# A change to a kernel

A Trainium2 kernel in raw Bass. Each change is traced through the code before it is run; then its result is given, and at the end why.

## The inputs

From the reference program:

~~~python
D_MODEL = 1024
BATCH = 1
SEQ = 2048
DEPTH = 1
GRID_W = 64
HEAD_DIM = 64
N_Q_HEADS = 8
N_KV_HEADS = 2
Q_PER_KV = N_Q_HEADS // N_KV_HEADS
ATTN_WIDTH = N_Q_HEADS * HEAD_DIM
KV_WIDTH = N_KV_HEADS * HEAD_DIM
N_FOURIER_GROUPS = 4
FOURIER_GROUP_DIM = 128
FOURIER_WIDTH = N_FOURIER_GROUPS * FOURIER_GROUP_DIM
IN_WIDTH = ATTN_WIDTH + 2 * KV_WIDTH + FOURIER_WIDTH + 2 * D_MODEL
ROPE_THETA = 10000.0
ROPE_PAIRS_PER_AXIS = HEAD_DIM // 4
Q_BLOCK = 128
D_FF = 2816
CONV_WIDTH = 3
NORM_EPS = 1e-6
kernel_name = "hybrid_gqa_fnet_convffn_block"
_drawn_inputs = setup_inputs
def setup_inputs(seed: int = 0) -> dict:
    key = jax.random.key(seed)
    ks = jax.random.split(key, 19)
    L = DEPTH
    def nrm(k, shape, scale):
        return jax.random.normal(k, shape, jnp.float32) * scale
    return {
        "x": nrm(ks[0], (BATCH, SEQ, D_MODEL), 1.0),
        "c": nrm(ks[1], (BATCH, D_MODEL), 1.0),
        "w_ada": nrm(ks[2], (L, D_MODEL, 6 * D_MODEL), 0.5 * D_MODEL ** -0.5),
        "b_ada": nrm(ks[3], (L, 6 * D_MODEL), 0.01),
        "mix_pre_g": 1.0 + nrm(ks[4], (L, D_MODEL), 0.02),
        "w_in": nrm(ks[5], (L, D_MODEL, IN_WIDTH), D_MODEL ** -0.5),
        "q_norm_g": 1.0 + nrm(ks[6], (L, HEAD_DIM), 0.02),
        "k_norm_g": 1.0 + nrm(ks[7], (L, HEAD_DIM), 0.02),
        "b_gate": nrm(ks[8], (L, 2 * D_MODEL), 0.01),
        "w_attn_branch": nrm(ks[9], (L, ATTN_WIDTH, D_MODEL), ATTN_WIDTH ** -0.5),
        "w_fourier_branch": nrm(ks[10], (L, FOURIER_WIDTH, D_MODEL), FOURIER_WIDTH ** -0.5),
        "w_out": nrm(ks[11], (L, D_MODEL, D_MODEL), D_MODEL ** -0.5),
        "mix_post_g": 1.0 + nrm(ks[12], (L, D_MODEL), 0.02),
        "ffn_pre_g": 1.0 + nrm(ks[13], (L, D_MODEL), 0.02),
        "w_up": nrm(ks[14], (L, D_MODEL, 2 * D_FF), D_MODEL ** -0.5),
        "conv_w": nrm(ks[15], (L, CONV_WIDTH, 2 * D_FF), CONV_WIDTH ** -0.5),
        "conv_b": nrm(ks[16], (L, 2 * D_FF), 0.01),
        "w_down": nrm(ks[17], (L, D_FF, D_MODEL), D_FF ** -0.5),
        "ffn_post_g": 1.0 + nrm(ks[18], (L, D_MODEL), 0.02),
    }
def setup_inputs(seed=0):
    import zlib
    import numpy as np
    out = dict(_drawn_inputs(seed))
    spreads = {}
    factors = {'b_ada': 3.787,
     'mix_pre_g': 8.0,
     'q_norm_g': 8.0,
     'k_norm_g': 8.0,
     'b_gate': 38.752,
     'mix_post_g': 8.0,
     'ffn_pre_g': 19.392,
     'conv_b': 40.302,
     'ffn_post_g': 33.136}
    for name, (base, spread) in spreads.items():
        noise = np.random.default_rng([zlib.crc32(name.encode()), seed]).standard_normal(out[name].shape)
        drawn = base * np.exp(spread * noise) if base else spread * noise
        out[name] = __import__('jax').numpy.asarray(drawn.astype(out[name].dtype))
    for name, factor in factors.items():
        out[name] = (out[name] * factor).astype(out[name].dtype)
    return out
~~~

## The kernel

This version passes the check below. Parts that the changes do not touch are left out, as marked.

~~~python
import math
from contextlib import ExitStack
import numpy as np
import concourse.bass as bass
from concourse import mybir
F32 = mybir.dt.float32
F32R = mybir.dt.float32r
ALU = mybir.AluOpType
ACT = mybir.ActivationFunctionType
AX = mybir.AxisListType
P = 128
D = 1024
S = 2048
KD = D // P
NT = S // P
BLK = 512
NB = S // BLK
HD = 64
NH = 8
NQC = NH * HD // P
NKV = 2
NG = 4
FW = NG * P
# ... lines 24 to 31 left out
class Res:
    def __init__(self, nc, tag):
        self.nc, self.tag, self.ctx, self.sem_nums = nc, tag, ExitStack(), []
# ... lines 35 to 38 left out
    def sb(self, name, shape, dt=F32):
        return self.ctx.enter_context(self.nc.sbuf_tensor(f"{self.tag}_{name}", shape, dt))
# ... lines 41 to 46 left out
    def ps(self, name, shape, dt=F32):
        return self.ctx.enter_context(self.nc.psum_tensor(f"{self.tag}_{name}", shape, dt))
    def sem(self, name):
        handle = self.ctx.enter_context(self.nc.semaphore(f"{self.tag}_{name}"))
        self.sem_nums.append(handle.num)
        return handle
# ... lines 53 to 56 left out
def product3(pe, out, w_hi, w_lo, x_hi, x_lo, first, last):
    pe.matmul(out, w_hi, x_hi, start=first, stop=False)
    pe.matmul(out, w_hi, x_lo, start=False, stop=False)
    return pe.matmul(out, w_lo, x_hi, start=False, stop=last)
class Ada:
    KINDS = ("shift", "scale", "gate")
# ... lines 63 to 73 stand in the diff
        self.col = r.sb("ada_col", [P, KD])
# ... lines 75 to 81 stand in the diff
        sp.dma_start(self.gains[:], self.pre_g).then_inc(self.s_small, 16)
    def load_first(self, sp, i, first, last):
        at = self.PARTS[i] * D
        for k in range(first, last, 2):
# ... lines 86 to 95 stand in the diff
        sp.dma_start(brow, self.b_ada[:, part * D:(part + 1) * D].broadcast_to([P, D])).then_inc(self.s_row[g], 16)
        sp.dma_start(row, self.post_g[j:j + 1, :].broadcast_to([P, D])).then_inc(self.s_row[g], 16)
    def store_row(self, sp, g):
# ... lines 99 to 121 stand in the diff
                m = pe.matmul(self.ps_row(self.GATES.index(i), n), self.ones[:], acc[:, n * BLK:(n + 1) * BLK],
                              start=True, stop=True)
        else:
            for k in range(KD):
                m = pe.matmul(self.ps_col[:, KD * i + k:KD * i + k + 1], acc[:, k * P:(k + 1) * P], self.ones[:, 0:1],
                              start=True, stop=True)
        m.then_inc(self.s_sum, 1)
# ... lines 129 to 135 stand in the diff
            dve.wait_ge(self.s_row[g], 32)
            for n in range(D // BLK):
                cols = slice(n * BLK, (n + 1) * BLK)
                ins = dve.tensor_tensor(brow[:, cols], self.ps_row(g, n), brow[:, cols], ALU.add)
            ins.then_inc(self.s_fin, 1)
            dve.wait_ge(self.s_fin, 2 * i + 1)
# ... lines 142 to 147 stand in the diff
        if kind == "scale":
            dve.wait_ge(self.s_fin, 2 * i + 1)
            dve.scalar_tensor_tensor(self.mod[:, 2 * j, :], self.col[:], 1.0, self.gains[:, j, :], ALU.add, ALU.mult)\
# ... lines 151 to 157 stand in the diff
    FB = 3
    NU = NB * KD
    SLOT = [0, 1, 2, 3, None, None, None, None, 4, 5, 0, 1, 2, 3, 4, 5]
    ON_DVE = (1, 3, 5, 7)
    with Res(nc, "first") as r:
        x = r.sb("x", [P, XS, D])
        w_hi, w_lo = (r.sb(n, [P, KD, FW], F32R) for n in ("w_hi", "w_lo"))
        w_ada = r.sb("w_ada", [P, 2, D])
        acc = r.sb("acc", [P, D])
# ... lines 167 to 170 left out
        ps = r.ps("ps", [P, RING, BLK])
        ps_f = r.ps("ps_f", [P, FB, FW])
        ps_col = r.ps("ps_col", [P, BLK])
        raw_hi, raw_lo = (nc.alloc_sbuf_tensor_at(f"first_raw_{n}", [P, KD, S], F32, offset=h_at + i * KD * S * 4)
                          for i, n in enumerate(("hi", "lo")))
        early = raw_lo[:].rearrange("p k (a d) -> p (k a) d", d=D)
# ... lines 177 to 195 stand in the diff
                return raw_hi[:, at:at + 2, 3 * BLK:4 * BLK]
            return x[:, SLOT[n], :].rearrange("p (c q) -> p c q", q=BLK)
        def tile_sem(n):
            return s_x1[n - TB] if SLOT[n] is None else s_x[SLOT[n]]
# ... lines 200 to 203 left out
        def staged(k):
            return w_st[k // 2][:, k % 2 * FW:(k % 2 + 1) * FW]
        with r.block() as block:
            @block.sync
            def _(sp):
                def load_x(first, last):
                    for n in range(first, last):
# ... lines 211 to 219 stand in the diff
                load_x(0, 4)
                ada.load_first(sp, 0, 4, 8)
                ada.load_small(sp)
                for i in range(KD // 2):
                    sp.dma_start(w_st[i].rearrange("p (k f) -> p k f", f=FW),
# ... lines 225 to 243 stand in the diff
                sp.wait_ge(s_st0, 16)
                for i in range(2):
# ... lines 246 to 252 stand in the diff
                        if n:
# ... lines 254 to 259 stand in the diff
                    cols = slice(b * BLK, (b + 1) * BLK)
# ... lines 261 to 266 stand in the diff
                        act.wait_ge(s_fd, ON_DVE.index(k) + 1)
                    act.activation(h_hi[:, k, cols], src, ACT.Identity, bias=shift, scale=scale).then_inc(s_hi, 1)
                def evict(t):
# ... lines 270 to 272 left out
                    act.activation(out[:, t % 2, :], ps_f[:, t % FB, :], ACT.Copy).then_inc(s_ev, 1)
                    act.wait_ge(s_ev, t + 1)
# ... lines 275 to 285 stand in the diff
                root(1)
                for b in range(NB):
# ... lines 288 to 294 left out
                    if b + 1 < NB:
# ... lines 296 to 309 stand in the diff
                    for j in range(TB):
                        at = tile(TB * b + j)
                        dve.tensor_scalar(at, at, stat(b, 3)[:, j:j + 1], None, ALU.mult).then_inc(s_xn, 1)
                def full(k):
                    dve.wait_ge(s_tr, k + 1)
                    dve.tensor_scalar(raw_lo[:, k, 0:BLK], ps[:, k % RING, :], ada.mod[:, 0, k:k + 1],
                                      ada.mod[:, 1, k:k + 1], ALU.mult, ALU.add).then_inc(s_fd, 1)
                def low(b, k):
                    cols = slice(b * BLK, (b + 1) * BLK)
                    dve.wait_ge(s_hi, KD * b + k + 1)
                    if b == 0 and k in ON_DVE:
                        dve.wait_ge(s_fd, ON_DVE.index(k) + 1)
                    dve.tensor_tensor(h_lo[:, k, cols], raw_lo[:, k, cols], h_hi[:, k, cols], ALU.subtract).then_inc(s_lo, 1)
                step = 0
                def later(many):
                    nonlocal step
# ... lines 326 to 344 stand in the diff
                ada.finish(dve, 0)
                for k in range(KD):
                    ada.accumulate(dve, 1, k)
                ada.finish(dve, 1)
                for k in range(0, KD, 2):
                    dve.wait_ge(ada.s_fin, 4)
# ... lines 351 to 368 stand in the diff
                    n = KD * b + k
                    if k == 0:
                        pe.wait_ge(s_xn, TB * (b + 1))
                    if n >= RING:
                        pe.wait_ge(s_hi, n - RING + 1)
                    for j in range(TB):
                        m = pe.transpose(ps[:, k % RING, j * P:(j + 1) * P], tile(TB * b + j)[:, k // 4, k % 4 * P:(k % 4 + 1) * P],
                                         ident[:])
                    m.then_inc(s_tr, 1)
                def products(t, k):
# ... lines 379 to 381 left out
                    pe.wait_ge(s_lo, t // TB * KD + k + 1)
                    m = product3(pe, ps_f[:, t % FB, :], h_hi[:, k, cols], h_lo[:, k, cols], w_hi[:, k, :], w_lo[:, k, :],
                                 k == 0, k == KD - 1)
                    if k == KD - 1:
                        m.then_inc(s_mm, 1)
# ... lines 387 to 397 stand in the diff
                        products(t, k)
# ... lines 399 to 403 left out
                    turn(1, k)
# ... lines 405 to 424 stand in the diff
    C1, C2, C3 = (math.cos(2 * math.pi * n / N1) for n in (1, 2, 3))
    NV = 53
    PER = 2 * KD // NG
    NC = NQKV + 2 * KD
# ... lines 429 to 437 stand in the diff
        cos, sin = side[:, 0, :], side[:, 1, :]
# ... lines 439 to 441 left out
        head_mean, mx, mx2 = (small[:, i, :] for i in range(1, 4))
# ... lines 443 to 455 left out
        ps = [ps_a[:, 0, :], ps_a[:, 1, :], ps_b[:, 0, :], ps_b[:, 1, :]]
        s_c, s_rt, s_eps = r.sem("consts"), r.sem("rotation_tables"), r.sem("eps_written")
        s_w = [r.sem(f"w_loaded{i}") for i in range(2)]
        s_hi, s_lo, s_mm, s_zg, s_ms, s_std, s_rot, s_out, s_rope = (
            r.sem(n) for n in ("w_hi_made", "w_lo_made", "products", "zg_sq", "mean", "root", "rotated", "v_or_gate", "rope"))
# ... lines 461 to 463 left out
        s_tr, s_v, s_vst = r.sem("v_turned"), r.sem("v_split"), r.sem("v_stored")
# ... lines 465 to 476 left out
        with r.block() as block:
            @block.sync
            def _(sp):
                def load(c, u):
                    sp.dma_start(w_st[u][:], w_z[c].rearrange("p (k m) -> p k m", k=KD)).then_inc(s_w[u], 16)
# ... lines 482 to 484 left out
                for dst, src in ((cos, rope_cos), (sin, rope_sin)):
                    sp.dma_start(dst, src).then_inc(s_rt, 16)
                def swap_pairs(i):
                    sp.wait_ge(s_zg, i + 1)
# ... lines 489 to 495 stand in the diff
                            swap_pairs(NB * c + n)
                def load_f(g):
                    sp.dma_start(z, f_d.rearrange("t p c -> p t c")[:, :, g * P:(g + 1) * P]).then_inc(s_f, 16)
                def load_q(g):
                    sp.dma_start(q_hi[g % 2][:].bitcast(F32), qk_d[0, g]).then_inc(s_q[g % 2], 16)
                def store_gate(j, n):
                    sp.wait_ge(s_out, NB * (j + 1) + n + 1)
                    sp.dma_start(gates_d[n, j], out[:, n, :]).then_inc(s_gst[n], 16)
# ... lines 504 to 512 left out
                load_q(1)
# ... lines 514 to 520 stand in the diff
                        load_f(g)
# ... lines 522 to 540 left out
            def _(pool):
                for c in range(NQC + 1):
                    for n in range(NB):
                        cols = slice(n * BLK, (n + 1) * BLK)
                        pool.wait_ge(s_rhi, NB * c + n + 1)
                        pool.dma_start(qk_d[0, c, :, cols], hi_st[:, n, :].bitcast(F32)).then_inc(s_st[n], 16)
                        pool.wait_ge(s_rlo, NB * c + n + 1)
                        pool.dma_start(qk_d[1, c, :, cols], out[:, n, :]).then_inc(s_st[n], 16)
                n = 0
                def step(ins):
                    nonlocal n
                    n += 1
                    ins.then_inc(s_dft, 1)
                    pool.wait_ge(s_dft, NV * group + n)
# ... lines 555 to 620 left out
                for group in range(NG):
# ... lines 622 to 626 left out
                    assert n == NV, n
                    pool.tensor_copy(eo.bitcast(F32R), z).then_inc(s_z, 1)
                    pool.wait_ge(s_z, 2 * group + 1)
                    pool.tensor_tensor(z.bitcast(F32R), z, eo.bitcast(F32R), ALU.subtract).then_inc(s_z, 1)
                for n in range(NB):
                    pool.wait_ge(s_st[n], STORED)
# ... lines 633 to 640 stand in the diff
                    if c or n >= 2:
                        act.wait_ge(s_rot, 4 * c + n - 1)
                    act.activation(std[:, n % 2, :], ps_ms[:, n % 2, :], ACT.Sqrt, bias=eps[:, 0:1]).then_inc(s_std, 1)
# ... lines 644 to 650 stand in the diff
                    if c:
                        act.wait_ge(s_mm, 4 * c)
                    hi_part(c + 1, (c + 1) // 2, (c + 1) % 2)
                    for n in range(NB):
# ... lines 655 to 658 left out
                        act.activation(sq[:, n % 2, :], ps[n], ACT.Square).then_inc(s_zg, 1)
# ... lines 660 to 669 left out
                for n in range(NB):
# ... lines 671 to 674 left out
                    act.activation(out[:, n, :], ps[n], ACT.Copy).then_inc(s_out, 1)
                for j in range(2 * KD):
                    if NQKV + j + 1 < NC:
                        next_hi(NQKV + j)
                    for n in range(NB):
                        act.wait_ge(s_mm, 4 * (NQKV + j) + n + 1)
                        if j == 0:
                            act.wait_ge(s_tr, n + 1)
                        else:
                            act.wait_ge(s_gst[n], 16 * j)
                        act.activation(out[:, n, :], ps[n % 2], ACT.Sigmoid, bias=bg[:, j:j + 1]).then_inc(s_out, 1)
# ... lines 686 to 699 stand in the diff
                    for n in range(NB):
# ... lines 701 to 719 left out
                def split_v(n):
                    src = ps_sw[:, n % 2, :].rearrange("p (t a d) -> p a t d", a=NKV, d=HD)
                    dve.wait_ge(s_tr, n + 1)
# ... lines 723 to 728 left out
                    for a in range(NKV):
                        dve.tensor_tensor(at[a][:, :, HD:P], src[:, a], at[a][:, :, 0:HD], ALU.subtract).then_inc(s_v, 1)
# ... lines 731 to 753 left out
            def _(pe):
# ... lines 755 to 763 left out
                def rope_products(c, n):
# ... lines 765 to 767 left out
                    if c or n >= 2:
# ... lines 769 to 775 stand in the diff
                        if c <= NQC and n >= 2:
# ... lines 777 to 780 left out
                def turn_v(n):
# ... lines 782 to 788 left out
                    m.then_inc(s_tr, 1)
                def max_scores(m):
# ... lines 791 to 803 left out
                    for a in range(2):
                        rows = slice(a * HD, (a + 1) * HD)
                        q = pe.matmul(ps_m[m % UNITS][:, a, :], q_hi[g % 2][rows, tile * P:(tile + 1) * P],
# ... lines 807 to 813 stand in the diff
                        block_products(n, j % 2, n % 2, units[i])
# ... lines 815 to 817 left out
                pe.transpose(ps_ms[:, 0, 0:P], mx2, ident[:]).then_inc(s_mt, 1)
        return s_st
def fourier_phase(nc, heads, z_d, t_pos, t_chan, yT_d, used_sems):
    with Res(nc, "fft") as r:
# ... lines 822 to 844 left out
        with r.block() as block:
# ... lines 846 to 906 left out
            def _(dve):
# ... lines 908 to 922 left out
                behind = None
                for n, (kind, g, i) in enumerate(steps):
                    if behind is not None:
                        low_part(*behind)
                    behind = (g, i // 2) if kind == "G" and (i % 2 or i == K1 - 1) else None
# ... lines 928 to 966 left out
class Heads:
    def __init__(self, r, qk_d, v_d, m_d):
        self.qk_d, self.v_d, self.m_d = qk_d, v_d, m_d
        self.kv = [r.sb(f"kv{a}", [P, 3, S], F32R) for a in range(NKV)]
        self.q1, self.q2 = ([r.sb(f"{n}_0", [P, S], F32R)] for n in ("q1", "q2"))
        self.s_kv = [r.sem(f"kv_loaded{a}") for a in range(NKV)]
        self.s_q = [r.sem(f"q_loaded{i}") for i in range(2)]
        self.s_zero = r.sem("constant_rows")
    def load_kv(self, sp, a):
        rows = slice(a * HD, (a + 1) * HD)
# ... lines 977 to 980 left out
    def load_q(self, sp, h):
        u, c, rows = h % 2, h // 2, slice(h % 2 * HD, (h % 2 + 1) * HD)
# ... lines 983 to 987 left out
        for n, slots in (("q1", self.q1), ("q2", self.q2)):
# ... lines 989 to 997 left out
def attention_phase(nc, heads, ones, o_d, sums_d):
# ... lines 999 to 1004 left out
    RING = 8
    SCALE = HD ** -0.5
    with Res(nc, "att") as r:
# ... lines 1008 to 1012 left out
        acc = r.sb("acc", [P, 2, 2 * BLK])
# ... lines 1014 to 1020 left out
        s_s, s_exp, s_hi, s_lo, s_pv = (r.sem(n) for n in ("scores", "exp", "p_hi", "p_lo", "pv"))
        s_add, s_fold, s_ones = r.sem("added"), r.sem("fold_steps"), r.sem("ones_rounded")
        s_sum, s_rc, s_oc = (r.sem(n) for n in ("sum", "sum_copied", "o_copied"))
# ... lines 1024 to 1028 left out
        with r.block() as block:
# ... lines 1030 to 1052 left out
            def _(act):
# ... lines 1054 to 1059 left out
                def hi(s):
# ... lines 1061 to 1090 left out
            def _(dve):
                def lo(s):
# ... lines 1093 to 1181 left out
    def __init__(self, nc, tag, at):
        self.nc, self.tag, self.at = nc, tag, at
    def sb(self, name, shape, dt=F32):
        made = self.nc.alloc_sbuf_tensor_at(f"{self.tag}_{name}", shape, dt, offset=self.at)
        size = math.prod(shape[1:]) * (2 if dt == mybir.dt.bfloat16 else 4)
        self.at += (size + 31) // 32 * 32
        assert self.at <= self.nc.sbuf_usable_end, (name, self.at)
        return made
    def row_sb(self, name, shape, dt=F32):
        first = self.at
        made = self.sb(name, shape, dt)
        self.at = first + (self.at - first + ROW - 1) // ROW * ROW
# ... lines 1194 to 1197 left out
        self.h_d, self.ident, self.scale, self.shift = h_d, ident, scale, shift
# ... lines 1199 to 1201 left out
        self.h_at = self.low_at + 2 * KD * D * 4
# ... lines 1203 to 1210 left out
        self.h_lo, self.h_hi = (place.sb(n, [P, KD, HALF], F32R) for n in ("h_lo", "h_hi"))
# ... lines 1212 to 1223 left out
        for part, h in enumerate((self.h_hi, self.h_lo)):
# ... lines 1225 to 1228 left out
    def __init__(self, sec, x1, stats, staged, stored, first, junk, banks):
        self.sec, self.x1, self.staged, self.junk, self.banks = sec, x1, staged, junk, banks
        self.stored, self.first, self.slots = stored, KD * first, len(stored)
        self.sums, self.mean, self.std, self.rstd = (stats[:, i * self.TB:(i + 1) * self.TB] for i in range(4))
    def squares(self, act, b, j):
        s, n = self.sec, self.TB * b + j
        if n:
            act.wait_ge(s.s_sq, n)
        act.activation(self.junk, self.x1[:, j, :], ACT.Square, accum_out=self.sums[:, j:j + 1]).then_inc(s.s_sq, 1)
    def root(self, act, b):
        act.wait_ge(self.sec.s_mean, b + 1)
        act.activation(self.std, self.mean, ACT.Sqrt).then_inc(self.sec.s_std, 1)
# ... lines 1241 to 1268 left out
        use, u = divmod(KD * b + k - self.first, self.slots)
# ... lines 1270 to 1272 left out
        u, use, full, hi = self.slot(b, k)
# ... lines 1274 to 1279 left out
    def low(self, dve, b, k):
        s = self.sec
        _, _, full, hi = self.slot(b, k)
        dve.wait_ge(s.s_hi, KD * b + k + 1)
        dve.tensor_tensor(full.bitcast(F32R), full, hi.bitcast(F32R), ALU.subtract).then_inc(s.s_lo, 1)
    def store(self, act, b, k):
        s = self.sec
        u, _, full, hi = self.slot(b, k)
        cols = slice(b * BLK, (b + 1) * BLK)
        act.wait_ge(s.s_lo, KD * b + k + 1)
        for part, src in enumerate((hi, full)):
# ... lines 1291 to 1297 left out
    low = Place(nc, "merge", sec.w_st_at)
    w_st = low.sb("w_st", [P, 2, D])
# ... lines 1300 to 1311 left out
    low = Place(nc, "merge", sec.after_stats)
# ... lines 1313 to 1315 left out
    sums, mean, std, rstd = (stats[:, 2 * i:2 * i + 2] for i in range(4))
# ... lines 1317 to 1320 left out
    s_w = [r.sem(f"w_loaded{i}") for i in range(2)]
# ... lines 1322 to 1329 left out
        r.sem(n) for n in ("w_hi_made", "w_lo_made", "act_steps", "branch", "merge_steps"))
    s_sq, s_mean, s_std, s_rstd, s_n1 = (r.sem(n) for n in ("squares", "mean", "root", "rstd", "scaled"))
# ... lines 1332 to 1606 left out
    def __init__(self, r, place, w_up):
        self.w_up = w_up
        self.st = place.sb("w_st", [P, 2, D])
        self.w_hi, self.w_lo = (place.sb(n, [P, 2, KD, P], F32R) for n in ("wu_hi", "wu_lo"))
        self.after = place.at
        self.s_w = [r.sem(f"wu_loaded{i}") for i in range(2)]
        self.s_whi, self.s_wlo = r.sem("wu_hi_made"), r.sem("wu_lo_made")
# ... lines 1614 to 1625 left out
def feeding(nc, r, sec, w_dn, conv, gate_rows, gk_d, x1_d, out_d):
# ... lines 1627 to 1629 left out
    TILES, FIRST_TILE, OFF = (NT // 2 - 1, NT // 2 + 1), (0, NT // 2 - 1), (P, 0)
# ... lines 1631 to 1633 left out
    h_hi, h_lo = sec.h_hi, sec.h_lo
# ... lines 1635 to 1642 left out
    low = Place(nc, "ffn", wu.after)
# ... lines 1644 to 1669 left out
        r.sem(n) for n in ("up", "u_copied", "conv_steps", "conv", "gelu", "g", "g_hi_made", "g_lo_made"))
    s_gst, s_gk = ([r.sem(f"{n}{v}") for v in range(2)] for n in ("g_stored", "g_loaded"))
    s_dn, s_y, s_sq, s_std, s_rstd, s_n, s_o, s_last = (
        r.sem(n) for n in ("down", "y_added", "squares", "root", "rstd", "scaled", "out", "last_out"))
# ... lines 1674 to 1692 left out
        def finish(half):
            first, n = FIRST_TILE[half], TILES[half]
            for t in range(first, first + n):
                if t == NT - 1:
                    for c in range(2):
                        cols = slice(c * BLK, (c + 1) * BLK)
                        sp.wait_ge(s_last, c + 1)
                        sp.dma_start(out_d[t][:, cols], y[:, t % SLOTS, cols]).then_inc(s_st, 16)
                    continue
                sp.wait_ge(s_o, t + 1)
                sp.dma_start(out_d[t], y[:, t % SLOTS, :]).then_inc(s_st if half else s_stored[t], 16)
                if t + 2 < first + n:
                    load_x1(t + 2)
# ... lines 1706 to 1743 left out
    def scalar(act):
# ... lines 1745 to 1795 left out
        def finish(half):
            done = downs(NP * (half + 1) - 1)
            for t in range(TILES[half]):
                k = FIRST_TILE[half] + t
                act.wait_ge(s_y, done + 2 * t + 2)
                if k:
                    act.wait_ge(s_sq, k)
                act.activation(junk[:], y[:, slot(half, t), :], ACT.Square, accum_out=sums[:, k:k + 1]).then_inc(s_sq, 1)
                act.wait_ge(s_sq, k + 1)
                act.activation(std[:, k:k + 1], sums[:, k:k + 1], ACT.Sqrt, bias=eps[:, 0:1], scale=1.0 / D)\
                    .then_inc(s_std, 1)
# ... lines 1807 to 1814 left out
    def vector(dve):
# ... lines 1816 to 1898 left out
        def finish(half):
            n = TILES[half]
            for t in range(n):
                add_tile(NP * (half + 1) - 1, t)
                if half and t:
                    norm_tile(half, t - 1)
            if half:
                norm_tile(half, n - 1)
# ... lines 1907 to 2014 left out
def program(nc, x, c, w_ada, b_cols, b_ada, pre_g, post_g, w_f, w_z, b_gate, qk_g, w_branch, w_out, w_up, conv, w_dn,
            t_pos, t_chan, rope_cos, rope_sin, head_mean, ident_d, out, scratch_kind="Internal"):
    def scratch(name, shape, dt=F32):
        return nc.dram_tensor(f"scratch_{name}", shape, dt, kind=scratch_kind).ap()
    gate_rows = scratch("gate_rows", [P, 2, D])
    f_d = scratch("f", [NT, P, FW])
    qk_d = scratch("qk", [2, NQC + 1, P, S])
    gates_d = scratch("gates", [NB, 2 * KD, P, BLK])
# ... lines 2023 to 2032 left out
    with Res(nc, "keep") as keep:
        ident = keep.sb("ident", [P, P])
        ones = keep.sb("ones", [P, P])
        mod = keep.sb("mod", [P, 4, KD])
        c_act = keep.sb("c_act", [P, KD])
        with Res(nc, "h1") as h1:
# ... lines 2039 to 2047 stand in the diff
            fourier_phase(nc, heads, z_d, t_pos, t_chan, yT_d, range(first_sem, kept[0].num))
            attention_phase(nc, heads, ones, o_d, sums_d)
        with Res(nc, "second") as second:
            sec = Second(nc, second, w_up, h_d, ident, mod[:, 2, :], mod[:, 3, :])
            with Res(nc, "mix") as m, Res(nc, "feed") as f:
                mix = mixing(nc, m, sec, x, w_branch, w_out, o_d, sums_d, rec_d, yT_d, gates_d, gate_rows[:, 0, :], x1_d)
                feed = feeding(nc, f, sec, w_dn, conv, gate_rows[:, 1, :], gk_d, x1_d, out)
                second_phase(second, mix, feed)
def tables():
# ... lines 2057 to 2069 left out
    head_mean = np.kron(np.eye(2), np.full((HD, HD), 1.0 / HD))
# ... lines 2071 to 2124 left out
~~~

## The check

Each version is built for the chip and then run in the instruction-level simulator with its race detector on. The run must end, and the outputs must be finite and agree with the reference within bounds. A version can fail by a data race, a semaphore race, a deadlock, NaN or inf, wrong values, a read of memory that it has not written, or a refusal by the build. The simulator fills memory that was never written with NaN and refuses most reads of bytes that still belong to an earlier tile. The race detector takes semaphore waits and drains, with what follows from them, as order. Queue order serves between TensorE's matmuls and transposes, except in the row-tile case below; on another engine it does not order a compute instruction's write after an earlier compute instruction's read, whatever the distance. It also counts as data races, when nothing orders them, two engines on one PSUM bank and 32-partition quadrant, reads included; two matmuls from different row tiles of one tiling mode into one bank and quadrant; and two Pool instructions in which different Q7 cores both read or both write the same 16 partitions, the cores being counted from each operand's start partition. A wait on an engine's compute instruction covers its earlier compute instructions. Most reads of SBUF or PSUM bytes last written under another tensor's name are refused, padding included.

## Change 1, to the kernel above

~~~diff
--- before.py
+++ after.py
@@ -63,11 +63,12 @@
     PARTS = (0, 1, 3, 4, 2, 5)
     GATES = (4, 5)
     FIRST = 2
-    def __init__(self, r, c_act, w_ada, b_cols, b_ada, pre_g, post_g, ones, mod, gate_rows, first_w, slots, acc, rows,
-                 ps_col, ps_row):
+    FIRST_COLS = BLK // 2
+    def __init__(self, r, c_act, w_ada, b_cols, b_ada, pre_g, post_g, ones, mod, gate_rows, first_w, slots, slot_of, acc,
+                 rows, ps_col, ps_row):
         self.c_act, self.w_ada, self.b_cols, self.b_ada = c_act, w_ada, b_cols, b_ada
         self.pre_g, self.post_g, self.ones, self.mod, self.gate_rows = pre_g, post_g, ones, mod, gate_rows
-        self.first_w, self.slots, self.acc, self.rows = first_w, slots, acc, rows
+        self.first_w, self.slots, self.slot_of, self.acc, self.rows = first_w, slots, slot_of, acc, rows
         self.ps_col, self.ps_row = ps_col, ps_row
         self.bias = r.sb("ada_bias", [P, 6 * KD])
         self.gains = r.sb("ada_gains", [P, 2, KD])
@@ -75,7 +76,7 @@
         self.s_small, self.s_out = r.sem("ada_small"), r.sem("ada_stored")
         self.s_row = [r.sem(f"ada_rows_loaded{g}") for g in range(2)]
         self.s_pair = [r.sem(f"ada_first{i}") for i in range(KD)]
-        self.s_w = [r.sem(f"ada_w{i}") for i in range(2)]
+        self.s_w = [r.sem(f"ada_w{i}") for i in range(len(slots))]
         self.s_acc, self.s_sum, self.s_fin = r.sem("ada_summed"), r.sem("ada_over_partitions"), r.sem("ada_steps")
     def load_small(self, sp):
         sp.dma_start(self.bias[:], self.b_cols).then_inc(self.s_small, 16)
@@ -86,10 +87,17 @@
             n = KD * i + k
             src = self.w_ada[k:k + 2, :, at:at + D].rearrange("k p d -> p k d")
             sp.dma_start(self.first_w(n, 2), src).then_inc(self.s_pair[n // 2], 16)
-    def load_later(self, sp, n):
+    def step(self, i, k):
+        return KD * (i - 1) + k + 1
+    def later(self, n):
+        return KD * (self.FIRST - 1) + n + 1
+    def load_later(self, sp, n, behind):
         i, k = divmod(n, KD)
         at = self.PARTS[self.FIRST + i] * D
-        sp.dma_start(self.slots(n % 2), self.w_ada[k][:, at:at + D]).then_inc(self.s_w[n % 2], 16)
+        u = self.slot_of[n]
+        if behind is not None:
+            sp.wait_ge(self.s_acc, self.later(behind))
+        sp.dma_start(self.slots[u], self.w_ada[k][:, at:at + D].rearrange("p (c q) -> p c q", q=BLK)).then_inc(self.s_w[u], 16)
     def load_rows(self, sp, g):
         j, part = g, self.PARTS[self.GATES[g]]
         brow, row = self.rows[g]
@@ -99,23 +107,33 @@
         sp.wait_ge(self.s_fin, 2 * (self.GATES[g] + 1))
         sp.dma_start(self.gate_rows[:, g, :], self.rows[g][1]).then_inc(self.s_out, 16)
     def accumulate(self, dve, i, k):
-        n = KD * i + k
-        acc, c = self.acc[i], self.c_act[:, k:k + 1]
+        acc, c = self.acc[i].rearrange("p (c q) -> p c q", q=BLK), self.c_act[:, k:k + 1]
         if i < self.FIRST:
-            w = self.first_w(n, 1)
+            n = KD * i + k
+            w = self.first_w(n, 1).rearrange("p (c q) -> p c q", q=BLK)
             if n % 2 == 0:
                 dve.wait_ge(self.s_pair[n // 2], 16)
         else:
-            m = n - KD * self.FIRST
-            w = self.slots(m % 2)
-            dve.wait_ge(self.s_w[m % 2], 16 * (m // 2 + 1))
+            n = KD * (i - self.FIRST) + k
+            u = self.slot_of[n]
+            w = self.slots[u]
+            dve.wait_ge(self.s_w[u], 16 * (self.slot_of[:n].count(u) + 1))
         if k == 0:
             dve.tensor_scalar(acc, w, c, None, ALU.mult).then_inc(self.s_acc, 1)
         else:
-            dve.wait_ge(self.s_acc, n)
+            dve.wait_ge(self.s_acc, self.step(i, k - 1))
             dve.scalar_tensor_tensor(acc, w, c, acc, ALU.mult, ALU.add).then_inc(self.s_acc, 1)
+    def first_part(self, pe, k):
+        if k % 2 == 0:
+            pe.wait_ge(self.s_pair[k // 2], 16)
+        for n in range(KD):
+            at = self.FIRST_COLS + KD * k + n
+            m = pe.matmul(self.ps_col[:, at:at + 1], self.first_w(k, 1)[:, n * P:(n + 1) * P], self.c_act[:, k:k + 1],
+                          start=True, stop=True)
+        if k == KD - 1:
+            m.then_inc(self.s_sum, 1)
     def over_partitions(self, pe, i):
-        pe.wait_ge(self.s_acc, KD * (i + 1))
+        pe.wait_ge(self.s_acc, self.step(i, KD - 1))
         acc = self.acc[i]
         if i in self.GATES:
             for n in range(D // BLK):
@@ -129,7 +147,7 @@
     def finish(self, dve, i):
         part = self.PARTS[i]
         j, kind = part // 3, self.KINDS[part % 3]
-        dve.wait_ge(self.s_sum, i + 1)
+        dve.wait_ge(self.s_sum, 4 if i in (2, 3) else i + 1)
         if kind == "gate":
             g = self.GATES.index(i)
             brow, row = self.rows[g]
@@ -142,6 +160,13 @@
             dve.tensor_tensor(row, brow, row, ALU.mult).then_inc(self.s_fin, 1)
             return
         dve.wait_ge(self.s_small, 32)
+        if i == 0:
+            by_group = self.ps_col[:, self.FIRST_COLS:self.FIRST_COLS + KD * KD].rearrange("p (k n) -> p n k", n=KD)
+            dve.tensor_reduce(self.col[:], by_group, AX.X, ALU.add).then_inc(self.s_fin, 1)
+            dve.wait_ge(self.s_fin, 1)
+            dve.tensor_tensor(self.mod[:, 1, :], self.col[:], self.bias[:, part * KD:(part + 1) * KD], ALU.add)\
+                .then_inc(self.s_fin, 1)
+            return
         dst = self.mod[:, 2 * j + 1, :] if kind == "shift" else self.col[:]
         dve.tensor_tensor(dst, self.ps_col[:, KD * i:KD * (i + 1)], self.bias[:, part * KD:(part + 1) * KD], ALU.add)\
             .then_inc(self.s_fin, 1)
@@ -151,7 +176,7 @@
                 .then_inc(self.s_fin, 1)
         else:
             dve.sem_inc(self.s_fin, 1)
-def first_phase(nc, x_d, ident_d, ident, ones, c_d, c_act, w_f, w_z, w_st0, h_hi, h_lo, h_at, f_d, ada_args):
+def first_phase(nc, x_d, ident_d, ident, ones, c_d, c_act, w_f, w_z, w0, h_hi, h_lo, h_at, f_d, ada_args):
     TB = BLK // P
     RING = 4
     XS = 6
@@ -177,19 +202,25 @@
         def first_w(n, many):
             return early[:, n, :] if many == 1 else early[:, n:n + many, :]
         first_acc = [raw_hi[:, i, BLK:BLK + D] for i in range(2)]
-        accs = first_acc + [acc[:], acc[:], acc[:], x[:, 0, :]]
-        rows = [(x[:, 1 + 2 * g, :], x[:, 2 + 2 * g, :]) for g in range(2)]
-        ada = Ada(r, c_act, *ada_args, first_w, lambda u: w_ada[:, u, :], accs, rows, ps_col,
-                  lambda g, n: ps[:, 2 * g + n, :])
+        accs = first_acc + [acc[:], w_ada[:, 1, :]] * 2
+        rows = [(x[:, 2, :], x[:, 4, :]), (x[:, 5, :], x[:, 0, :])]
+        in_h = [raw_lo[:, 2 * u:2 * u + 2, b * BLK:(b + 1) * BLK] for b in (3, 2) for u in range(4)]
+        slots = in_h + [at.rearrange("p (c q) -> p c q", q=BLK) for at in (w_ada[:, 0, :], x[:, 0, :], x[:, 1, :])]
+        IN_W, IN_X = 8, (9, 10)
+        slot_of = [0, 1, 4, 5, 2, 3, 6, 7] + [(IN_W, 0, 1, 2, 3)[n % 5] for n in range(12)]
+        LATE = len(slot_of)
+        slot_of += [(*IN_X, IN_W)[n % 3] for n in range(4 * KD - LATE)]
+        ada = Ada(r, c_act, *ada_args, first_w, slots, slot_of, accs, rows, ps_col, lambda g, n: ps[:, 2 * g + n, :])
+        w_st0, w0_hi, w0_lo = w0
         w_st = [w_st0[:].rearrange("p k m -> p (k m)"), w_ada[:, 0, :], w_ada[:, 1, :], out[:].rearrange("p a f -> p (a f)")]
         s_x = [r.sem(f"x{i}") for i in range(XS)]
         s_x1 = [r.sem(f"x_second{i}") for i in range(TB)]
         s_w = [r.sem(f"w{i}") for i in range(KD // 2)]
         s_out = [r.sem(f"out{i}") for i in range(2)]
         names = ("c_loaded", "ident_loaded", "silu", "squares", "mean", "root", "rstd", "scaled", "turned", "full_dve", "hi",
-                 "lo", "w_hi_made", "w_lo_made", "mm", "copied", "first_w_loaded")
+                 "lo", "w_hi_made", "w_lo_made", "mm", "copied", "first_w_loaded", "first_w_hi")
         (s_c, s_id, s_silu, s_sq, s_mean, s_std, s_rstd, s_xn, s_tr, s_fd, s_hi, s_lo, s_whi, s_wlo, s_mm, s_ev,
-         s_st0) = (r.sem(n) for n in names)
+         s_st0, s_w0) = (r.sem(n) for n in names)
         def tile(n):
             if SLOT[n] is None:
                 at = 2 * (n - TB)
@@ -211,9 +242,9 @@
                         sp.dma_start(tile(n), x_d[n].rearrange("p (c q) -> p c q", q=BLK)).then_inc(tile_sem(n), 16)
                 def load_later(first, last):
                     for n in range(first, last):
-                        if n >= 2:
-                            sp.wait_ge(ada.s_acc, KD * ada.FIRST + n - 1)
-                        ada.load_later(sp, n)
+                        u = slot_of[n]
+                        used = [m for m in range(n) if slot_of[m] == u]
+                        ada.load_later(sp, n, used[-1] if used else None)
                 sp.dma_start(c_raw[:], c_d).then_inc(s_c, 16)
                 ada.load_first(sp, 0, 0, 4)
                 sp.dma_start(ident[:], ident_d).then_inc(s_id, 16)
@@ -225,19 +256,24 @@
                                  w_f[2 * i:2 * i + 2].rearrange("k p f -> p k f")).then_inc(s_w[i], 16)
                 ada.load_first(sp, 1, 0, 8)
                 load_x(4, 8)
+                sp.wait_ge(ada.s_sum, 1)
+                load_later(0, 4)
+                load_x(8, 10)
+                sp.wait_ge(ada.s_acc, ada.step(1, KD - 1))
+                load_later(4, 8)
                 sp.wait_ge(s_wlo, KD)
-                load_later(0, 2)
-                load_x(8, 10)
                 sp.dma_start(w_st0[:], w_z[0].rearrange("p (k m) -> p k m", k=KD)).then_inc(s_st0, 16)
+                load_later(8, 9)
                 sp.wait_ge(s_tr, KD)
                 load_x(10, 14)
-                load_later(2, 18)
+                load_later(9, LATE)
                 sp.wait_ge(s_tr, 3 * KD)
                 load_x(14, 16)
-                load_later(18, 4 * KD)
+                load_later(LATE, 4 * KD)
                 sp.wait_ge(s_tr, NU)
-                for g in range(2):
-                    ada.load_rows(sp, g)
+                ada.load_rows(sp, 0)
+                sp.wait_ge(ada.s_acc, ada.later(4 * KD - 1))
+                ada.load_rows(sp, 1)
                 for g in range(2):
                     ada.store_row(sp, g)
                 sp.wait_ge(ada.s_out, 32)
@@ -246,7 +282,7 @@
                     sp.wait_ge(s_out[i], 16 * NT // 2)
             @block.scalar
             def _(act):
-                def root(b):
+                def squares(b):
                     for j in range(TB):
                         n = TB * b + j
                         act.wait_ge(*loaded(n))
@@ -254,6 +290,7 @@
                             act.wait_ge(s_sq, n)
                         act.activation(junk[:].rearrange("p (c q) -> p c q", q=BLK), tile(n), ACT.Square,
                                        accum_out=stat(b, 0)[:, j:j + 1]).then_inc(s_sq, 1)
+                def root(b):
                     act.wait_ge(s_mean, b + 1)
                     act.activation(stat(b, 2), stat(b, 1), ACT.Sqrt).then_inc(s_std, 1)
                 def unit(b, k):
@@ -261,6 +298,8 @@
                     act.wait_ge(s_tr, KD * b + k + 1)
                     scale, shift = ada.mod[:, 0, k:k + 1], ada.mod[:, 1, k:k + 1]
                     src = ps[:, k % RING, :]
+                    if b >= 2 and k == 0:
+                        act.wait_ge(ada.s_acc, ada.later(7 if b == 2 else LATE - 1))
                     if b or k not in ON_DVE:
                         act.activation(raw_lo[:, k, cols], src, ACT.Identity, bias=shift, scale=scale)
                     else:
@@ -275,11 +314,13 @@
                     act.dma_start(f_d[t], out[:, t % 2, :]).then_inc(s_out[t % 2], 16)
                 act.wait_ge(s_c, 16)
                 act.activation(c_act[:], c_raw[:], ACT.Silu).then_inc(s_silu, 1)
+                squares(0)
                 root(0)
                 for k in range(KD):
                     if k % 2 == 0:
                         act.wait_ge(s_w[k // 2], 16)
                     act.activation(w_hi[:, k, :], staged(k), ACT.Copy).then_inc(s_whi, 1)
+                squares(1)
                 act.wait_ge(ada.s_fin, 4)
                 for k in range(KD):
                     unit(0, k)
@@ -296,14 +337,20 @@
                         for k in range(4, KD):
                             unit(b + 1, k)
                     if b + 2 < NB:
+                        squares(b + 2)
                         root(b + 2)
                     if near == 2:
                         evict(TB * b + 3)
+                    if b + 2 == NB:
+                        act.wait_ge(ada.s_acc, ada.later(4 * KD - 1))
+                        act.wait_ge(s_st0, 16)
+                        act.activation(w0_hi[:], w_st0[:], ACT.Copy).then_inc(s_w0, 1)
             @block.vector
             def _(dve):
-                def scale_rows(b):
+                def mean(b):
                     dve.wait_ge(s_sq, (b + 1) * TB)
                     dve.tensor_scalar(stat(b, 1), stat(b, 0), 1.0 / D, EPS, ALU.mult, ALU.add).then_inc(s_mean, 1)
+                def scale_rows(b):
                     dve.wait_ge(s_std, b + 1)
                     dve.reciprocal(stat(b, 3), stat(b, 2)).then_inc(s_rstd, 1)
                     dve.wait_ge(s_rstd, b + 1)
@@ -326,19 +373,14 @@
                     for _ in range(many):
                         i, k = divmod(step, KD)
                         i += ada.FIRST
-                        if k == 0 and i in (3, 4):
-                            dve.wait_ge(ada.s_sum, i)
-                        if k == 0 and i == 5:
-                            dve.wait_ge(s_tr, 3 * KD)
+                        if k == 0 and i >= 4:
+                            dve.wait_ge(ada.s_sum, i - 1)
                         ada.accumulate(dve, i, k)
                         step += 1
                 dve.memset(ones[:], 1.0)
                 dve.wait_ge(s_silu, 1)
-                for k in range(4):
-                    ada.accumulate(dve, 0, k)
+                mean(0)
                 scale_rows(0)
-                for k in range(4, KD):
-                    ada.accumulate(dve, 0, k)
                 for k in range(KD):
                     dve.wait_ge(s_whi, k + 1)
                     dve.tensor_tensor(w_lo[:, k, :], staged(k), w_hi[:, k, :], ALU.subtract).then_inc(s_wlo, 1)
@@ -351,18 +393,29 @@
                     full(k + 1)
                     low(0, k)
                     low(0, k + 1)
-                later(3)
+                mean(1)
                 scale_rows(1)
-                for b in range(1, NB):
-                    for k in range(KD):
-                        low(b, k)
-                        later(2 if k % 4 == 3 and (b, k) != (NB - 1, KD - 1) else 1)
-                    if b < 3:
-                        ada.finish(dve, b + 1)
-                        scale_rows(b + 1)
+                later(2)
+                for k in range(KD):
+                    low(1, k)
+                    later(2 if k % 4 == 3 else 1)
+                mean(2)
+                scale_rows(2)
+                for k in range(KD):
+                    low(2, k)
+                    later(1)
+                assert step == LATE, step
+                mean(3)
+                scale_rows(3)
+                for k in range(KD):
+                    low(3, k)
+                    later(2 if k % 2 else 1)
                 assert step == 4 * KD, step
-                for i in ada.GATES:
+                for i in (2, 3, 4):
                     ada.finish(dve, i)
+                dve.wait_ge(s_w0, 1)
+                dve.tensor_tensor(w0_lo[:], w_st0[:], w0_hi[:], ALU.subtract).then_inc(s_w0, 1)
+                ada.finish(dve, 5)
             @block.tensor
             def _(pe):
                 def turn(b, k):
@@ -387,11 +440,15 @@
                 def product_tile(t):
                     for k in range(KD):
                         products(t, k)
+                pe.wait_ge(s_silu, 1)
+                for k in range(4):
+                    ada.first_part(pe, k)
                 pe.wait_ge(s_id, 16)
                 for k in range(RING):
                     turn(0, k)
-                for i in range(2):
-                    ada.over_partitions(pe, i)
+                for k in range(4, KD):
+                    ada.first_part(pe, k)
+                ada.over_partitions(pe, 1)
                 pe.wait_ge(s_wlo, KD)
                 for k in range(KD):
                     for t in range(2):
@@ -405,20 +462,19 @@
                 product_tile(3)
                 for k in range(4, KD):
                     turn(1, k)
-                ada.over_partitions(pe, 2)
                 for b in range(1, NB):
                     for j in range(TB):
                         product_tile(TB * b + j)
                         if b + 1 < NB and j in (1, 2):
                             for k in range(4 * (j - 1), 4 * j):
                                 turn(b + 1, k)
-                            if j == 2 and b == 1:
-                                ada.over_partitions(pe, 3)
+                            if b == 1:
+                                ada.over_partitions(pe, j + 1)
                         if b + 1 == NB and j < 2:
                             pe.wait_ge(s_hi, NU)
                             ada.over_partitions(pe, ada.GATES[j])
         return min(r.sem_nums)
-def proj_phase(nc, w_z, w_st0, hT_hi, hT_lo, b_gate, qk_g, rope_cos, rope_sin, head_mean_d, ident, f_d, qk_d, gates_d,
+def proj_phase(nc, w_z, w0, hT_hi, hT_lo, b_gate, qk_g, rope_cos, rope_sin, head_mean_d, ident, f_d, qk_d, gates_d,
                z_d, v_d, m_d):
     NQKV = NQC + 2
     NROPE = NB * (NQC + 1)
@@ -429,9 +485,11 @@
     NU = NT * NB
     UNITS = 3
     with Res(nc, "proj") as r:
-        w_st = [w_st0, r.sb("w_st1", [P, KD, P])]
-        w_hi = [r.sb(f"w_hi{i}", [P, KD, P], F32R) for i in range(2)]
-        w_lo = [r.sb(f"w_lo{i}", [P, KD, P], F32R) for i in range(2)]
+        w_st, w_hi, w_lo = ([first] for first in w0)
+        w_st.append(r.sb("w_st1", [P, KD, P]))
+        for n, w in (("hi", w_hi), ("lo", w_lo)):
+            r.sb(f"room_of_w_{n}0", [P, KD, P])
+            w.append(r.sb(f"w_{n}1", [P, KD, P], F32R))
         out = r.sb("out", [P, NB, BLK])
         side_at = (nc.sbuf_base + 31) // 32 * 32
         side = r.sb("side", [P, 4, S])
@@ -489,7 +547,8 @@
                     for a in range(2):
                         sp.dma_start(rot[a:P:2, i % 2, :], zg[1 - a:P:2, i % 2, :]).then_inc(s_sw[i % 2], 16)
                 for c in range(NQKV):
-                    sp.wait_ge(s_lo, c + 1)
+                    if c:
+                        sp.wait_ge(s_lo, c)
                     load(c + 2, c % 2)
                     if c <= NQC:
                         for n in range(NB):
@@ -514,7 +573,7 @@
                 for j in range(2 * KD):
                     g, in_quarter = divmod(j, PER)
                     if NQKV + j + 2 < NC:
-                        sp.wait_ge(s_lo, NQKV + j + 1)
+                        sp.wait_ge(s_lo, NQKV + j)
                         load(NQKV + j + 2, j % 2)
                     if in_quarter == 0 and g:
                         sp.wait_ge(s_zst, 32 * g)
@@ -633,8 +692,7 @@
             @block.scalar
             def _(act):
                 def hi_part(c, i, u):
-                    if c:
-                        act.wait_ge(s_w[u], 16 * i + 16 * u)
+                    act.wait_ge(s_w[u], 16 * i + 16 * u)
                     act.activation(w_hi[u][:], w_st[u][:], ACT.Copy).then_inc(s_hi, 1)
                 def root(c, n):
                     act.wait_ge(s_ms, 4 * c + n + 1)
@@ -644,7 +702,6 @@
                 def rotated_hi(i):
                     act.wait_ge(s_rot, i + 1)
                     act.activation(hi_st[:, i % NB, :], out[:, i % NB, :], ACT.Copy).then_inc(s_rhi, 1)
-                hi_part(0, 0, 0)
                 act.wait_ge(s_c, 16 * 3)
                 act.wait_ge(s_eps, 1)
                 for c in range(NQC + 1):
@@ -686,14 +743,13 @@
             @block.vector
             def _(dve):
                 def lo_part(c, u):
-                    dve.wait_ge(s_hi, c + 1)
+                    dve.wait_ge(s_hi, c)
                     dve.tensor_tensor(w_lo[u][:], w_st[u][:], w_hi[u][:], ALU.subtract).then_inc(s_lo, 1)
                 def rotated_lo(i):
                     dve.wait_ge(s_rhi, i + 1)
                     dve.tensor_tensor(out[:, i % NB, :].bitcast(F32R), out[:, i % NB, :], hi_st[:, i % NB, :],
                                       ALU.subtract).then_inc(s_rlo, 1)
                 dve.memset(eps[:], EPS).then_inc(s_eps, 1)
-                lo_part(0, 0)
                 dve.wait_ge(s_rt, 16 * 2)
                 for c in range(NQC + 1):
                     lo_part(c + 1, (c + 1) % 2)
@@ -769,7 +825,8 @@
                         pe.wait_ge(s_rot, 4 * c + n - 1)
                     pe.matmul(ps_ms[:, n % 2, :], head_mean, sq[:, n % 2, :], start=True, stop=True).then_inc(s_ms, 1)
                 for c in range(NQC + 2):
-                    pe.wait_ge(s_lo, c + 1)
+                    if c:
+                        pe.wait_ge(s_lo, c)
                     for n in range(NB):
                         if c:
                             pe.wait_ge(s_zg, 4 * (c - 1) + n + 1)
@@ -807,7 +864,7 @@
                                       k_hi[rows, quarter * BLK:(quarter + 1) * BLK], start=True, stop=True)
                     q.then_inc(s_un, 1)
                 for j in range(2 * KD):
-                    pe.wait_ge(s_lo, NQKV + j + 1)
+                    pe.wait_ge(s_lo, NQKV + j)
                     for n in range(NB):
                         i = NB * j + n
                         pe.wait_ge(s_out, NB + i - 1 if i >= 2 else i + 1)
@@ -2039,9 +2096,12 @@
             h_at = (nc.sbuf_base + 31) // 32 * 32
             h_hi, h_lo = (h1.sb(n, [P, KD, S], F32R) for n in ("hi", "lo"))
             w_st0 = h1.sb("w_st0", [P, KD, P])
-            first_sem = first_phase(nc, x, ident_d, ident, ones, c, c_act, w_f, w_z, w_st0, h_hi, h_lo, h_at, f_d,
+            w0_at = (nc.sbuf_base + 31) // 32 * 32 + D * 4
+            w0 = [w_st0] + [nc.alloc_sbuf_tensor_at(f"first_w_{n}", [P, KD, P], F32R, offset=w0_at + i * 2 * D * 4)
+                            for i, n in enumerate(("hi", "lo"))]
+            first_sem = first_phase(nc, x, ident_d, ident, ones, c, c_act, w_f, w_z, w0, h_hi, h_lo, h_at, f_d,
                                     (w_ada, b_cols, b_ada, pre_g, post_g, ones, mod, gate_rows))
-            kept = proj_phase(nc, w_z, w_st0, h_hi, h_lo, b_gate, qk_g, rope_cos, rope_sin, head_mean, ident, f_d,
+            kept = proj_phase(nc, w_z, w0, h_hi, h_lo, b_gate, qk_g, rope_cos, rope_sin, head_mean, ident, f_d,
                               qk_d, gates_d, z_d, v_d, m_d)
         with Res(nc, "heads") as shared:
             heads = Heads(shared, qk_d, v_d, m_d)
~~~

### Trace

1. The hunks in order.
- `Ada`: `FIRST_COLS`=256, `slot_of`, one `s_w` per slot.
- `load_later` waits on `s_acc` itself. `step`/`later` renumber `s_acc`.
- `accumulate` uses 3-D views. `first_part` puts part 0 on the PE into `ps_col` columns 256..319.
- `finish`: parts 2 and 3 wait for `s_sum` 4; part 0 reduces over PSUM.
- `first_phase`: eleven slots, new `accs`/`rows`, and `s_w0`.
- SP, ACT, DVE and PE orders are changed. ACT and DVE write `w0_hi`/`w0_lo`.
- `proj_phase`: part 0's split is removed and `s_hi`/`s_lo` counts drop by one; `room_of_w_*` tensors are added.
- `program`: two tensors are placed at `w0_at` under the names `first_w_hi` and `first_w_lo`.

2. Counts of `s_acc`. Part 1 gives 1..8 (`step(1,k)`=k+1). Later n gives 9+n, so n=7 is 16, n=19 is 28 and n=31 is 40. DVE runs 2, then 8+2 in block 1 (12), 8 in block 2 (20 = `LATE`, which is 8+12), then 12 in block 3 (32). Both asserts hold.

3. Counts of `s_sum`. `first_part` gives 1 at k=7, `over_partitions(1)` 2, parts 2 and 3 give 3 and 4 in b=1 at j=1 and j=2, and the gates 5 and 6. `finish(0)` waits 1, `finish(1)` 2, `finish(2)` and `finish(3)` 4, the gates i+1. `s_fin` after `finish(0)` is 2, as the later `2*i+1` waits need.

4. Is part 0 computed right? `matmul(ps_col[:, 256+8k+n], first_w(k)[:, n*P:...], c_act[:, k:k+1])` gives, per output channel, the sum over p of w·c. `"p (k n) -> p n k"` followed by a reduce over X sums k, and the destination is [P,8]. Each matmul has start and stop, so clearing the bank's bits harms no finished data. DVE takes one PSUM input, which is legal.

5. Does PE write the `ps_col` bank while DVE reads it? `over_partitions(1)` waits `s_acc` 8, whose accumulates follow `finish(0)` on DVE, and a wait covers earlier instructions. Parts 2 and 3 are written after accumulates that follow `finish(1)`, and DVE reads only at `s_sum` 4. `self.col` is read in `finish(0)` and rewritten in `finish(1)`; the chain `s_acc` 8, then `s_sum` 2, orders that.

6. Slots in `raw_lo`. `early` row n covers k=n//2, half n%2. Part 0 holds k 0..3 and part 1 holds k 4..7. n=0..3 use slots 0,1,4,5, which are k 0..3 of columns b=3 and b=2; `sp.wait_ge(ada.s_sum, 1)` frees them from PE. n=4..7 use slots 2,3,6,7, k 4..7, freed by `s_acc` 8. Block 2's units overwrite slots 4..7, last read at n=7, and ACT waits `later(7)`=16. Block 3 waits `later(19)`=28, past the last use of slots 0..3.

7. Reuse of a slot: n=9 takes slot 0 and waits n=0. n=13 takes IN_W and waits n=8. n=19 takes slot 0 and waits n=14. The wait value `16 * (count + 1)` for n=9 is 32, its second load. No slot has two loads in flight, so no other increment can fill the count.

8. Accumulators. `acc` serves parts 2 and 4; part 4 starts at n=16 after `s_sum` 3. `w_ada[:,1]` serves 3 and 5; part 5 waits `s_sum` 4. Its earlier staging role ended with the `s_whi` waits and DVE's own reads, covered by later self-waits.

9. Can the order hang? PE's `over_partitions(2)` needs n=7, done after `low(1,4)`, and `product_tile(4)` already needed all eight lows. `over_partitions(3)` needs n=15, done after `low(2,3)`; turns (2,0..7) precede it on PE, and ACT's unit(2,0) needs only count 16. SP stops at n=19 until n=14, in block 2, before `s_tr` 24 and tiles 14,15. `squares(3)` needs those tiles, but blocks 1 and 2 do not. `root(3)` waits `mean(3)`, after n=19, needing only `s_sum` 3. unit(3,0) waits 28, already reached. ACT's wait for 40 follows units (3,0..7), and DVE needs only SP loads and `s_sum` 4. No cycle shows; the eviction lines are partly left out.

10. Memory of `w0`. x starts at the base, so `w0_hi` at base+4096 is x slot 1 and `w0_lo` at base+12288 is slot 3. Slot 1 held tile 11 and late weights; `later(31)` closes it. Slot 3 held tile 13; DVE passes `s_sum` 5, after all transposes, and `s_sq` 16. Rows take 2, 4, 5 and 0: none overlap. Row 0 loads after `s_tr` 32, row 1 after `s_acc` 40 too. In proj, `w_st1` lies at base, `room_of_w_hi0` at +4096, `w_hi1` at +8192, `room_of_w_lo0` at +12288: they match.

11. Proj counts. hi_part(1) gives `s_hi` 1 and lo_part(1) waits 1. PE waits `s_lo` c for c≥1. load(2,0) overwrites `w_st0`, already split in the first phase. hi_part(2,1,0) waits `s_w[0]` 16, now its first load. The phase hand-over of `w0_lo` rests on the end of the block, whose lines are left out.

12. Who owns the new names? `Res.sb` names a tensor `f"{self.tag}_{name}"`. With tag "first", `r.sb(n, [P, KD, FW], F32R) for n in ("w_hi", "w_lo")` creates `first_w_hi` and `first_w_lo`. The new line `nc.alloc_sbuf_tensor_at(f"first_w_{n}", ...)` with n = "hi", "lo" spells exactly those names again, with shape [P,8,128] against [P,8,512] and other addresses. The older `first_raw_hi` avoided this. Every SBUF and PSUM tensor and every semaphore in the code carries a phase tag, which fits a builder that demands distinct names. The Trainium skill does not say what the builder does with a duplicate, and no printed line makes a name unique.

13. Weighing. Waits, slots, banks and counts close on the printed lines. The one flaw found is the duplicate tensor name of step 12, which would be met at build, before any run. If the builder renames duplicates instead, the version should pass; its riskiest access is then the `w0_hi` write over x slot 1, closed by `act.wait_ge(ada.s_acc, ada.later(4 * KD - 1))`. The forecast leans to a refusal by the build, with real doubt.

Verdict before the run: the build refuses it (chance of passing: 45 in 100).

### Result

The version passed the check. It also gave the right result on a Trainium2 chip.

## Why change 1 passed

A near version failed with a data race:

~~~text
PsumBankConflict: PSUM bank conflict (core 0): DVE READ(first_ps_col) and the earlier PE WRITE(first_ps_col) both use PSUM bank 7, partitions 0-31, and nothing orders them: the earlier instruction is PE instruction #352 and engine DVE is only synchronized with PE instructions through #344.
Prior Instruction I-1140 :  PE Matmult out=[dt.float32@first_ps_col_set+31:[[512, 128], [1, 1]]] in=[dt.float32@keep_ones_set:[[128, 128], [1, 1]], dt.float32@first_w_ada_set+1920:[[2048, 128], [1, 128]]] start_tensor_calc=True stop_tensor_calc=True tile_size=(128, 128) tile_position=(0, 0)  update:S[first_ada_over_partitions]++1
[cut]
~~~

From that version to this one:

~~~diff
--- before.py
+++ after.py
@@ -148,5 +148,5 @@
         part = self.PARTS[i]
         j, kind = part // 3, self.KINDS[part % 3]
-        dve.wait_ge(self.s_sum, i + 1)
+        dve.wait_ge(self.s_sum, 4 if i in (2, 3) else i + 1)
         if kind == "gate":
             g = self.GATES.index(i)
@@ -408,11 +408,10 @@
                 mean(3)
                 scale_rows(3)
-                ada.finish(dve, 2)
                 for k in range(KD):
                     low(3, k)
                     later(2 if k % 2 else 1)
                 assert step == 4 * KD, step
-                ada.finish(dve, 3)
-                ada.finish(dve, 4)
+                for i in (2, 3, 4):
+                    ada.finish(dve, i)
                 dve.wait_ge(s_w0, 1)
                 dve.tensor_tensor(w0_lo[:], w_st0[:], w0_hi[:], ALU.subtract).then_inc(s_w0, 1)
~~~

The easiest place to break is the `ps_col` bank, which PE and DVE share for parts 2 and 3. PE writes part 2 after `product_tile(5)` and the first four block 2 turns, and part 3 after `product_tile(6)` and the second four turns. With the `s_sum` value 3, only part 2's eight matmuls are known to be done.

The near version called `ada.finish(dve, 2)` before block 3's lows, under `i + 1` = 3. Its message fits exactly. The output at `first_ps_col_set+31` is column `KD * 3 + 7`, the last matmul of part 3, and its operand offset 1920 is 1024 + 7·128 in `w_ada[:, 1, :]`. DVE was synchronized through #344, and #352 is eight matmuls later. The columns differ but the bank is one, and the PSUM page says to guard by bank and quadrant, not by address.

Here `dve.wait_ge(self.s_sum, 4 if i in (2, 3) else i + 1)` covers both parts before either is read, and `for i in (2, 3, 4)` puts the reads after block 3's lows. Value 4 cannot hang, since part 3 needs only later step n=15, done in block 2. The gates write `ps`, not `ps_col`.

The trace in hindsight. Step 12 went wrong. It noticed rightly that `nc.alloc_sbuf_tensor_at(f"first_w_{n}", ...)` and `r.sb(n, ...)` under tag "first" spell the same names, `first_w_hi` and `first_w_lo`. It then took tagged names as a sign that the builder demands distinct ones. Nothing printed states such a rule.

What the printed code does show is that the two pairs are separate handles at separate addresses, used through separate variables (`w_hi`, `w0_hi`), and that proj reads the same `w0` handles that the first phase wrote. That supports right values once it is built. The passing version has the duplicate spelling, and it built and gave right results; how the builder treats the spelling internally is not shown.

Step 5 did visit the real risk and closed it with the right wait, but said only that DVE reads at 4. It did not say that at 3 part 3's matmuls could still be writing the bank. The recounted numbers of steps 2, 3, 6, 7 and 9 stand.

To carry over. When a PSUM read is moved relative to another engine's writes, check that its wait covers every write into that bank and quadrant that can be in flight, not only the columns read. A tensor name repeated between `nc.sbuf_tensor` and `nc.alloc_sbuf_tensor_at` is alone no ground for forecasting a refusal.
